# A change to a kernel

A Trainium2 kernel in raw Bass. Each change is traced through the code before it is run; then its result is given, and at the end why.

## The inputs

From the reference program:

~~~python
D_MODEL = 1024
BATCH = 1
SEQ = 512
DEPTH = 1
CONV_W = D_MODEL // 2
N_HEADS = 8
HEAD_DIM = (D_MODEL - CONV_W) // N_HEADS
ATTN_W = N_HEADS * HEAD_DIM
IN_COLS = 3 * CONV_W + 3 * ATTN_W
CONV_K = 3
D_FF = 2816
PLE_DIM = 256
DILATED_PAIRS = ((128, 1), (512, 4), (2048, 16))
BLOCK = 128
EPS = 1e-6
MIX_WIDTH = D_MODEL
A_HEADS = 4
A_DV = MIX_WIDTH // 2 // A_HEADS
A_DK = A_DV // 2
B_HEADS = 4
B_DV = MIX_WIDTH // 2 // B_HEADS
B_DK = B_DV // 2
A_QK = A_HEADS * A_DK
A_V = A_HEADS * A_DV
B_QK = B_HEADS * B_DK
B_V = B_HEADS * B_DV
GLA_RANK = 16
GLA_GATE_TEMP = 16.0
CONV_W_2 = 3
CHUNK = 64
IN_WIDTHS = (2 * A_QK, A_V, A_V, 4 * A_HEADS, B_QK, B_QK, B_V, B_V, 2 * GLA_RANK)
IN_COLS_2 = 2 * A_QK + A_V + A_V + 4 * A_HEADS + B_QK + B_QK + B_V + B_V + 2 * GLA_RANK
_drawn_inputs = setup_inputs
def setup_inputs(seed=0):
    out = dict(first_inputs(seed))
    for name, value in second_inputs(seed + 1).items():
        if name != "x":
            out[name + "_2"] = value
    return out
def setup_inputs(seed=0):
    import zlib
    import numpy as np
    out = dict(_drawn_inputs(seed))
    spreads = {}
    factors = {'conv_b': 7.12,
     'ffn_conv_b': 8.0,
     'g_ple': 6.096,
     'mlstm_conv_b_2': 4.954,
     'mlstm_norm_2': 3.201,
     'gla_b_2': 34.865,
     'ffn_conv_b_2': 6.084,
     'gla_norm_2': 5.644}
    for name, (base, spread) in spreads.items():
        noise = np.random.default_rng([zlib.crc32(name.encode()), seed]).standard_normal(out[name].shape)
        drawn = base * np.exp(spread * noise) if base else spread * noise
        out[name] = __import__('jax').numpy.asarray(drawn.astype(out[name].dtype))
    for name, factor in factors.items():
        out[name] = (out[name] * factor).astype(out[name].dtype)
    return out
~~~

## The kernel

This version passes the check below. Parts that the changes do not touch are left out, as marked.

~~~python
from contextlib import ExitStack
import concourse.bass as bass
from concourse import mybir
F32 = mybir.dt.float32
F32R = mybir.dt.float32r
ALU = mybir.AluOpType
ACT = mybir.ActivationFunctionType
P = 128
T = 512
NT = T // P
D = 1024
DK = D // P
# ... lines 13 to 37 left out
NPRM = _param_columns()
class Stage:
    def __init__(self, sem, base):
        self.sem = sem
# ... lines 42 to 64 left out
def tokens(j, n=1):
    return slice(j * P, (j + n) * P)
def build(nc, dram, out):
    ctx = ExitStack()
    with ctx:
# ... lines 70 to 78 left out
        KB = 1024
        X = put("X", [P, DK, T], F32)
# ... lines 81 to 91 left out
        TMP = put("TMP", [P, 4, T], F32)
        PAD = put("PAD", [P, 2, T + 2], F32)
        ACC = put("ACC", [P, T], F32)
        SQ = put("SQ", [P, 2, T], F32)
        RS = put("RS", [P, T], F32)
        PRM = put("PRM", [P, NPRM], F32)
        CST = put("CST", [P, 3, P], F32)
# ... lines 99 to 109 left out
        IDENT, INVD, BONE = (CST[:, i, :] for i in range(3))
# ... lines 111 to 137 left out
        SG = put("SG", [P, DK, T], F32, S_at + 32 * KB)
        PP = put("PP", [P, DK, T], F32, S_at + 48 * KB)
        GH = put("GH", [P, DK, T], F32R, S_at)
        GL = put("GL", [P, DK, T], F32R, S_at + 16 * KB)
        R = S_at + 32 * KB
        VB = put("VB", [P, NT, CW], F32, R)
        YB = put("YB", [P, H2, T], F32, R + 8 * KB)
        AO = put("AO", [P, NT, CW], F32, R + 16 * KB)
        KQT = put("KQT", [P, 2, 2, T], F32, R + 24 * KB)
        XG = put("XG", [P, 2, T], F32, R + 32 * KB)
# ... lines 148 to 156 left out
        YM = put("YM", [P, H2, T], F32, R + 24 * KB)
# ... lines 158 to 167 left out
        pb = [PS[:, i, :] for i in range(8)]
        def sem(name):
            return ctx.enter_context(nc.semaphore(name))
        def prm(name, i=0, rows=slice(0, P)):
            return PRM[rows, PCOLS[name] + i:PCOLS[name] + i + 1]
# ... lines 173 to 177 left out
        def ge(eng, s, v, more=0):
            if isinstance(s, Stage):
                s, more = s.sem, more + s.base
            eng.wait_ge(s, v + more)
# ... lines 182 to 186 left out
        LOGS = (TMP[:, 0:2, :], AQ[:])
        MINS = (TMP[:, 2:4, :], AK[:])
        DIST = ((TMP[:, 2:4, :], AO[:, 0:2, :]), (TMP[:, 2:4, :], KQT[:, 0, :, :]))
        def near_sums(n):
            k = 2 * (n % 2)
            return TMP[:, k:k + 2, 7 * HD:8 * HD]
        def conv_source(m):
            return pb[CBANK[m]] if m < 2 else TMP[:, m - 2, :]
# ... lines 195 to 199 left out
        MROWS = (PAD[0:8, 1, 0:T], SQ[0:8, 0, :])
        EPS_C, EPS64_C, ONE_C = prm("eps", 0), prm("eps", 1), prm("eps", 2)
# ... lines 202 to 211 left out
        s_ac = sem("s_ac")
        ALL = ("mix", "ffn", "ple", "mix2", "post", "ffn2", "fpost")
        SPLIT = tuple(n for n in ALL if n not in ("post", "fpost"))
        LAST = ("post", "fpost")
        def stages(w, names, per, fewer=()):
            s, counts = sem(f"s_{w}"), [per - (n in fewer) for n in names]
# ... lines 218 to 224 stand in the diff
        s_ms, s_sd, s_rs = stages("ms", ALL, 1), stages("sd", ALL, 1), stages("rs", ALL, 1)
        s_z, s_zsq, s_hms, s_hsd, s_qk = (sem(f"s_{w}") for w in ("z", "zsq", "hms", "hsd", "qk"))
        s_v, s_rc, s_rcd = sem("s_v"), sem("s_rc"), sem("s_rcd")
        s_cuf, s_cx, s_c0, s_yc, s_ycsq, s_ycacc, s_ycms, s_ycsd, s_yn, s_yl = (
            sem(f"s_{w}") for w in ("cuf", "cx", "c0", "yc", "ycsq", "ycacc", "ycms", "ycsd", "yn", "yl"))
        s_s, s_sc, s_nm, s_e, s_pt, s_ptc, s_pv, s_ya, s_yss, s_yan, s_yt, s_yh = (
# ... lines 231 to 236 left out
        s_pin, s_ph, s_pl, s_pgt, s_sg, s_pm, s_ppj, s_pp = (
# ... lines 238 to 254 left out
        STAB = (TMP[:, 2:4, :], STB)
        def state(h, m):
            if h == H2 - 1:
                return PS[:, 4 + m // 3, (m % 3) * (DV + 1):(m % 3 + 1) * (DV + 1)]
            return NUM[:, m, :]
        HSUM, HROOT = (2, 7, 7, 7), (3, 2, 7, 7, 7, 7, 7, 7)
        HTILE = tuple(RQ[:, e % 4, :] for e in range(6)) + (SQ[:, 0, :], SQ[:, 1, :])
        HCOL, CCOL = COL[:, 204:220], COL[:, 220:224]
        CONV = pb[0]
        TBANK = (7, 0, 1, 7, 4, 5, 6, 7)
# ... lines 265 to 270 stand in the diff
                                      "xg", "lm"))
        s_vb, s_aof, s_dd, s_ee, s_lv, s_gs, s_gb, s_sad, s_sao, s_go, s_oc, s_ybq = (
            sem(f"s_{w}") for w in ("vb", "aof", "dd", "ee", "lv", "gs", "gb", "sad", "sao", "go", "oc", "ybq"))
        s_apad, s_a1, s_a3, s_aqk, s_br, s_va, s_zero = (
            sem(f"s_{w}") for w in ("apad", "a1", "a3", "aqk", "br", "va", "zero"))
        s_bc, s_ms2, s_ad, s_w, s_sw, s_mo, s_hb, s_hf, s_hst, s_gn, s_y2t, s_y2h, s_y2l = (
            sem(f"s_{w}") for w in ("bc", "ms2", "ad", "w", "sw", "mo", "hb", "hf", "hst", "gn", "y2t",
# ... lines 278 to 286 left out
        def _(sp):
            def load_x(k):
                sp.dma_start(X[:, k:k + 2, :], dram["x"][:, k:k + 2, :]).then_inc(s_xin[k // 2], 16)
# ... lines 290 to 304 left out
            for k in range(OWN):
                ge(sp, s_x["fpost"], k + 1)
                sp.dma_start(out[:, k, :], X[:, k, :]).then_inc(s_out, 16)
            sp.wait_ge(s_out, 16 * DK)
        @block.gpsimd
        def _(pool):
            def split(u):
# ... lines 312 to 318 left out
                nc.gpsimd.tensor_tensor(WL[:, slot, 0:width], RAW[:, slot, 0:width],
                                        WH[:, slot, 0:width].bitcast(F32), ALU.subtract).then_inc(s_split, 1)
# ... lines 321 to 324 left out
            for half in range(2):
# ... lines 326 to 329 left out
                nc.gpsimd.tensor_tensor(WL[:, 0, c], RAW[:, 0, c], WH[:, 0, c].bitcast(F32), ALU.subtract
                                        ).then_inc(s_split if half else s_first, 1)
            split_range(1, 2)
            ge(pool, s_gl["mix"], DK)
            split_range(2, 3)
            ge(pool, s_acc["mix"], DK)
            split_range(3, UNITS["ffn"][0] + 3)
            ge(pool, s_gl["ffn"], DK)
# ... lines 338 to 343 left out
            for m in range(H2):
                pool.wait_ge(s_y2h, m + 1)
                nc.gpsimd.tensor_tensor(YL[:, H2 + m, :], BR[:, m, :], YH[:, H2 + m, :].bitcast(F32),
                                        ALU.subtract).then_inc(s_y2p, 1)
# ... lines 348 to 350 left out
            for m in range(OWN, DK):
                pool.wait_ge(s_mn, m - OWN + 1)
                nc.gpsimd.tensor_tensor(X[:, m, :], X[:, m, :], MIX2[:, m, :], ALU.add).then_inc(s_xpool, 1)
        @block.tensor
        def _(pe):
# ... lines 356 to 361 left out
            def col_tiles(u, slots, tiles, o, hi, lo, each=None, start=True, stop=True):
                s = u % NS
                for n, k in zip(slots, tiles):
                    if each is not None:
                        ge(pe, each, k + 1)
                    c = tokens(n)
# ... lines 368 to 372 left out
            def side_by_side(u0, banks, hi, lo, each, before):
                for n in range(len(banks)):
                    ready(u0 + n)
                for k in range(DK):
                    if k in before:
                        before[k]()
                    for part, stage in enumerate(each):
                        ge(pe, stage, k + 1)
                        for n, b in enumerate(banks):
                            s = (u0 + n) % NS
                            if part == 0:
                                nc.tensor.matmul(pb[b], WH[:, s, tokens(k)], hi[:, k, :], start=(k == 0), stop=False)
                                nc.tensor.matmul(pb[b], WL[:, s, tokens(k)], hi[:, k, :], start=False, stop=False)
                            else:
                                ins = nc.tensor.matmul(pb[b], WH[:, s, tokens(k)], lo[:, k, :], start=False,
# ... lines 388 to 390 left out
            def row_unit(u, n, hi, lo, banks=(4, 5, 6, 7), each=None, rows=range(NT), handed=None, free=None):
# ... lines 392 to 394 left out
                for t in rows:
                    if free is not None:
                        pe.wait_ge(free, t + 1)
                    for kk in range(2):
                        k = 2 * n + kk
                        c = slice(kk * T, (kk + 1) * T)
                        ins = mm3(pb[banks[t]], hi[:, k, tokens(t)], lo[:, k, tokens(t)], WH[:, s, c], WL[:, s, c],
                                  k == 0, k == DK - 1)
# ... lines 403 to 415 stand in the diff
                for part, src in enumerate((ACC, SQ[:, 1, :])):
                    if part:
                        ge(pe, s_sq[n], DK)
                    for t in range(NT):
                        ins = nc.tensor.matmul(pb[6][:, t:t + 1], src[:, tokens(t)], INVD[:, 0:1],
                                               start=(part == 0 and t == 0), stop=(part == 1 and t == NT - 1),
                                               skip_group_check=True)
                ins.then_inc(s_ms[n].sem, 1)
            def root_broadcast(n):
                for t in range(NT):
# ... lines 426 to 429 left out
                    ins = nc.tensor.matmul(RSP[:, tokens(t)], INVD, DIAG[:, t, :], start=True, stop=True)
                ins.then_inc(s_bcast[n].sem, 1)
            def column_sums(o, src, weights, width):
                for t in range(NT):
                    ins = nc.tensor.matmul(o[:, width * t:width * t + width], src[:, tokens(t)], weights,
                                           start=True, stop=True)
                return ins
            def turned_columns(o, src):
                for t in range(NT):
                    ins = nc.tensor.transpose(o[:, tokens(t)], src[:, tokens(t)], IDENT)
# ... lines 440 to 470 left out
            for tiles in (range(0, 4), range(4, 6), range(6, DK)):
                for u in range(2):
# ... lines 473 to 476 left out
                    ins = col_tiles(u, tiles, tiles, pb[u], AH, AL, s_gl["mix"], tiles[0] == 0, tiles[-1] == DK - 1)
                    if tiles[-1] == DK - 1:
                        ins.then_inc(s_used, 1)
            for n in range(4):
# ... lines 481 to 491 left out
                if n == 0:
                    pe.wait_ge(s_cst, 16)
                    ge(pe, s_acc["mix"], DK)
                    column_sums(pb[2], ACC, INVD[:, 0:1], 1).then_inc(s_ms["mix"].sem, 1)
# ... lines 496 to 562 left out
            for n in range(PAIRS + 2):
# ... lines 564 to 570 left out
                if n == 9:
                    pe.wait_ge(s_ycsp, 1)
                    turned_columns(CONV, TMP[:, 3, :]).then_inc(s_ycb, 1)
# ... lines 574 to 577 left out
                if n == 8:
                    pe.wait_ge(s_ycacc, CK)
                    pe.wait_ge(s_z, 7)
                    column_sums(CONV, ACC, INVD[:, 0:1], 1).then_inc(s_ycms, 1)
# ... lines 582 to 617 left out
            def ffn(f, norm, down, free):
                S, u0 = FS[f], UNITS[f][0]
                def chunk(c, each=None, root=None):
                    for w, s in enumerate((S["pad"], S["up"])):
# ... lines 622 to 625 left out
                        if root is not None and w == 0:
                            statistic(root)
                if f == "ffn2":
                    pe.wait_ge(s_mix, DK)
                    side_by_side(u0, range(4), AH, AL, (s_gh[norm], s_gl[norm]), {DK - 1: lambda: statistic(norm)})
                else:
                    ge(pe, s_x["ffn"], 4)
                    chunk(0, s_gl[norm])
# ... lines 634 to 637 left out
                def down_tile(m):
                    k0 = 0
                    wait(pe, free, 0, 1, m - 1)
                    for q, nt in enumerate(DOWN_TILES):
# ... lines 642 to 652 left out
            ffn("ffn", "ffn", "down", s_x["ple"])
            pe.wait_ge(s_pl, 2)
            for m in range(DK):
# ... lines 656 to 664 left out
                if m == 3:
                    statistic("ple")
            for m in range(DK):
# ... lines 668 to 673 left out
                col_unit(u, pb[m % 2], AH, AL, s_gl["ple"] if m == 0 else None).then_inc(s_used, 1)
            def key_query_unit(name, n, bank):
                u = UNITS[name][0] + n
                ready(u)
                col_unit(u, pb[bank], GH, GL).then_inc(s_used, 1)
            def decay_gates(pair):
                for d in range(2):
                    h = 2 * pair + d
                    nc.tensor.matmul(pb[2 + d], SEL[64:96, h * P:(h + 1) * P], SQ[64:96, 0, :],
                                     start=True, stop=True).then_inc(s_gpr, 1)
            def value_unit(name, n, k, each=None, handed=None, free=None):
                u = UNITS[name][0] + n
# ... lines 686 to 698 stand in the diff
            ge(pe, s_sd["mix2"], 1)
            pe.wait_ge(s_rcd, 2)
            decay_gates(0)
            value_unit("bvb", 0, 2)
            key_query_unit("q0", 0, 1)
            value_unit("bvc", 0, 3, handed=s_vt)
            for n in range(4):
                value_unit("ao", n, n, free=s_vb if n == 0 else None)
            def level_step(n):
# ... lines 708 to 726 left out
                for l, c in ((2, tokens(j)), (1, tokens(j ^ 1)), (0, slice(2 * P, T) if j < 2 else slice(0, 2 * P))):
                    kq = level(l)
                    for hh in range(2):
                        r = slice(hh * HD, (hh + 1) * HD)
                        ins = nc.tensor.matmul(PS[:, 2 + hh, c], kq[r, 0, tokens(j)], kq[r, 1, c],
                                               start=True, stop=True)
                ins.then_inc(s_gb, 1)
            def mix_step(n):
# ... lines 735 to 742 left out
                for hh in range(2):
                    h = 2 * p + hh
                    for i in range(NT):
                        ins = nc.tensor.matmul(PS[:, 6 + hh, tokens(i)], SAB[:, n % 2, hh, tokens(i)],
                                               VB[:, j, h * DV:(h + 1) * DV], start=(i == 0 and j == 0),
                                               stop=(i == NT - 1 and j == NT - 1), skip_group_check=True)
                ins.then_inc(s_go, 1)
            def turn_stack():
# ... lines 751 to 753 left out
                for t in range(NT):
                    ins = nc.tensor.transpose(pb[6][:, tokens(t)], STK[:, tokens(t)], IDENT)
# ... lines 756 to 768 left out
            def half_unit(u, o, half):
# ... lines 770 to 772 left out
                ins = col_tiles(u, ks, ks, o, GH, GL, start=(half == 0), stop=(half == 1))
# ... lines 774 to 805 left out
            for n in range(4):
                u = UNITS["av"][0] + n
                ready(u)
                row_unit(u, n, GH, GL, VBANK, handed=s_vt if n == 3 else None).then_inc(s_used, 1)
# ... lines 810 to 813 left out
            def lstm_scores(n):
# ... lines 815 to 826 left out
                nc.tensor.matmul(pb[2 + n % 2], kh[:, tokens(j)], ql, start=False, stop=True).then_inc(s_ms2, 1)
# ... lines 828 to 857 left out
            def turn_output(n):
# ... lines 859 to 869 left out
                src = YB[:, n, :] if n < H2 else YM[:, n - H2, :]
# ... lines 871 to 916 left out
        def _(act):
# ... lines 918 to 923 left out
            def norm_tile(n, gain, i, per, j, hi, x=None, split=True):
                src = at(X, i, j, per) if x is None else x
                if split:
                    wait(act, s_x[n], i, per, j + 1)
                    A(at(hi, i, j, per), src, ACT.Copy, scale=prm_at(gain, 0, i, per, j)).then_inc(s_gh[n].sem, 1)
                wait(act, s_acc[n], i, per, j - 1)
                A(SQ[:, j % 2, :], src, ACT.Square).then_inc(s_sq[n].sem, 1)
            def root_of_columns(n):
                ge(act, s_ms[n], 1)
                A(RCOL, pb[6][:, 0:NT], ACT.Sqrt, bias=prm("eps", 3), scale=2.0 ** -20).then_inc(s_sd[n].sem, 1)
                ge(act, s_rs[n], 1)
                for t in range(2, NT):
                    A(DIAG[:, t, :], IDENT, ACT.Copy, scale=RCOL[:, t:t + 1]).then_inc(s_adiag[n].sem, 1)
            def norm_root(n, bank=6):
                ge(act, s_ms[n], 1)
                A(RS[:], pb[bank], ACT.Sqrt, bias=EPS_C).then_inc(s_sd[n].sem, 1)
# ... lines 940 to 942 left out
            for k in range(DK):
                if k % 2 == 0:
                    act.wait_ge(s_xin[k // 2], 16)
                A(AH[:, k, :], X[:, k, :], ACT.Copy, scale=prm("g_mix", k)).then_inc(s_gh["mix"].sem, 1)
            for k in range(DK):
                if k >= 2:
                    ge(act, s_acc["mix"], k - 1)
                A(SQ[:, k % 2, :], X[:, k, :], ACT.Square).then_inc(s_sq["mix"].sem, 1)
# ... lines 951 to 953 left out
            A(RS[:], pb[3], ACT.Copy).then_inc(s_sd["mix"].sem, 1)
# ... lines 955 to 980 left out
            for t in range(NT):
                A(V[:, t, :], pb[4 + t], ACT.Copy, scale=RC[:, t:t + 1]).then_inc(s_v, 1)
# ... lines 983 to 988 left out
            def conv_square(j):
# ... lines 990 to 994 left out
                A(SQ[:, j % 2, :], YC[:, j, :], ACT.Square).then_inc(s_ycsq, 1)
            def attention_square(i):
                act.wait_ge(s_ya, PAIRS - i)
                A(TMP[:, 3, :], YA[:, i, :], ACT.Square, accum_out=YS[:, i:i + 1]).then_inc(s_yss, 1)
                act.wait_ge(s_yss, NT - i)
            def conv_high(j):
                act.wait_ge(s_yn, j + 1)
                A(YH[:, j, :], CN[:, j % 2, :], ACT.Copy).then_inc(s_ynh, 1)
# ... lines 1003 to 1008 left out
            def turned(n):
                w = (NT - n % NT) * P
                for hh in range(2):
# ... lines 1012 to 1014 left out
                    A(TURNED[2 * (n % 2) + hh][:, 0:w], pb[4 + hh][:, 0:w], ACT.Copy).then_inc(s_ptc, 1)
# ... lines 1016 to 1074 left out
            for b in range(CK):
                A(YH[:, CK + b, :], pb[4 + b], ACT.Copy, scale=prm("g_oa", b)).then_inc(s_yh, 1)
# ... lines 1077 to 1079 left out
            for m in range(DK):
                ge(act, s_x["ffn"], m + 1)
                A(AH[:, m, :], X[:, m, :], ACT.Copy, scale=prm("g_ffn", m)).then_inc(s_gh["ffn"].sem, 1)
            for m in range(DK):
                if m >= 2:
                    ge(act, s_acc["ffn"], m - 1)
                A(SQ[:, m % 2, :], X[:, m, :], ACT.Square).then_inc(s_sq["ffn"].sem, 1)
            def ffn(f, norm, func, down):
                S = FS[f]
                norm_root(norm)
                def chunk(i, j):
                    wait(act, S["pad"], i, 2, j + 1)
                    wait(act, S["h"], i, 2, j - 1)
                    A(TMP[:, j, :], PAD[:, j, 0:T], ACT.Identity, bias=prm_at("fcb" + sfx, 0, i, 2, j),
                      scale=prm_at("fcw" + sfx, 0, i, 2, j)).then_inc(S["t1"].sem, 1)
                    wait(act, S["t3"], i, 2, j + 1)
                    A(TMP[:, j, :], TMP[:, j, :], func).then_inc(S["act"].sem, 1)
                    wait(act, S["h"], i, 2, j + 1)
                    A(at(SH, i, j, 2), TMP[:, 2 + j, :], ACT.Copy).then_inc(S["sh"].sem, 1)
# ... lines 1099 to 1102 left out
                if f == "ffn":
# ... lines 1104 to 1106 left out
                    for q in range(2):
                        A(PH[:, q, :], PIN[:, q, :], ACT.Copy).then_inc(s_ph, 1)
                def tile(i, j):
                    if f == "ffn":
                        norm_tile("ple", "g_ple", i, 2, j, AH)
                    else:
# ... lines 1113 to 1116 left out
                        A(at(MIX2, i, j, 2), pb[4 + j], ACT.Copy, scale=prm_at("fpost2", 0, i, 2, j)
# ... lines 1118 to 1121 left out
            for m in range(DK):
                if m % 4 == 3:
                    act.wait_ge(s_used, UNITS["pproj"][0] + m // 4 + 1)
                else:
                    act.wait_ge(s_ppj, m - m // 4 + 1)
                A(PP[:, m, :], pb[PBANK[m % 4]], ACT.Copy).then_inc(s_pp, 1)
                if m == 3:
                    norm_root("ple")
                    act.dma_start(SEL[64:96, 0:H2 * P], dram["gla_w"]).then_inc(s_sel, 16)
# ... lines 1131 to 1138 stand in the diff
            act.dma_start(LM[:], dram["masks"]).then_inc(s_lm, 16)
            for d in range(2):
                act.dma_start(SEL[64 * d:64 * d + 40, d * H2 * P:(d + 1) * H2 * P],
                              dram["selectors"][40 * d:40 * d + 40, :]).then_inc(s_zero, 16)
            act.dma_start(NEG[:], dram["negmask"]).then_inc(s_zero, 16)
            def gate_abs(g):
                act.wait_ge(s_gm, g + 1)
                A(LOGS[g // 2][:, g % 2, :], pb[2 + g % 2], ACT.Abs, bias=prm("glab", g)).then_inc(s_gr, 1)
# ... lines 1147 to 1154 left out
            A(ROW[0], SQ[rows, 0, :], ACT.Identity, bias=prm("gib", 0, rows)).then_inc(s_gabs, 1)
            link(A(ROW[1], SQ[32:40, 0, :], ACT.Identity, bias=prm("gfb", 0, slice(32, 40))))
# ... lines 1157 to 1163 left out
            def stack_row():
                act.wait_ge(s_gabs, 2)
                A(STK[32:40, :], ROW[1], ACT.Copy).then_inc(s_stk, 1)
            def gate_columns():
                act.wait_ge(s_stt, 1)
                link(A(CG, pb[6].rearrange("p (t g r) -> p t g r", t=NT, g=4)[:, :, :, 0:8], ACT.Copy))
                A(CG[:, :, 2:4, :], CG[:, :, 2:4, :], ACT.Exp, scale=-1.0).then_inc(s_cols, 1)
            def keys_copied(p):
                act.wait_ge(s_dup, 2 * (p + 1))
                A(KQT[:, p, :, :], PS[:, KQ[p]:KQ[p] + 2, :], ACT.Copy).then_inc(s_kqc, 1)
            def sums_copied(p):
                act.wait_ge(s_xg, 2 * (p + 1))
                A(CUMP, XG[:], ACT.Copy).then_inc(s_xgc, 1)
# ... lines 1177 to 1179 left out
            for t in range(NT):
# ... lines 1181 to 1184 left out
                A(VB[:, t, :], pb[4 + t], ACT.Copy, scale=RC[:, t:t + 1]).then_inc(s_vb, 1)
# ... lines 1186 to 1191 left out
            def conv_first_tap(m):
                dst = (AQ if m < 2 else AK)[:, m % 2, :]
                act.wait_ge(s_apad, m + 1)
                A(dst, conv_source(m), ACT.Identity, bias=prm("mcb", m), scale=prm("mcw", 4 + m)).then_inc(s_a1, 1)
# ... lines 1196 to 1199 left out
            def heads_out(p):
                act.wait_ge(s_go, NT * (p + 1))
                act.wait_ge(s_lv, NL * (p + 1))
                A(YB[:, 2 * p:2 * p + 2, :], PS[:, 6:8, :], ACT.Copy).then_inc(s_oc, 1)
            def far_copied(n):
# ... lines 1205 to 1207 left out
                A(SAB[:, n % 2, :, :], PS[:, 2:4, :], ACT.Copy).then_inc(s_sao, 1)
# ... lines 1209 to 1246 left out
            for d in range(2):
                r, c = slice(64 * d, 64 * d + 40), slice(d * H2 * P, (d + 1) * H2 * P)
                A(SELR[r, c], SEL[r, c], ACT.Copy).then_inc(s_msh.sem, 1)
            link(A(MSTK[:], STK[:], ACT.Copy))
            A(MSTK[0:8, :], MROWS[0], ACT.Copy).then_inc(s_msh.sem, 1)
            A(MSTK[64:72, :], MROWS[1], ACT.Copy).then_inc(s_msh.sem, 1)
            A(SQ[64:72, 1, :], MROWS[1], ACT.Copy).then_inc(s_msh.sem, 1)
            for m in range(4):
                conv_gate(m)
            def score_high(ht):
                for w, src in enumerate((AK, AQ)):
                    act.wait_ge(s_aqk, ht + (3 if w == 0 else 1))
                    A(KQH[ht][:, w, :], src[:, ht, :], ACT.Copy).then_inc(s_kqh.sem, 1)
            act.wait_ge(s_lv, 2 * NL)
            score_high(0)
            A(VA[:, :, :, DV:DV + 1].rearrange("p t h o -> p (t h) o"),
              ONE_C.rearrange("p (a o) -> p a o", a=1).to_broadcast([P, NT * H2, 1]), ACT.Copy).then_inc(s_va, 1)
# ... lines 1264 to 1273 left out
            def high_gated(heads):
                for m in heads:
                    act.wait_ge(s_yg, m + 1)
                    A(YH[:, H2 + m, :], BR[:, m, :], ACT.Copy).then_inc(s_y2h, 1)
            def high_turned(heads):
                for m in heads:
                    act.wait_ge(s_y2t, H2 + m + 1)
                    A(YH[:, m, :], pb[TBANK[H2 + m]], ACT.Copy, scale=prm("mnorm", m)).then_inc(s_y2h, 1)
            def stabilisers_copied(h):
# ... lines 1283 to 1288 left out
                for d in range(2):
                    A(STAB[h % 2][:, d, :], pb[d], ACT.Copy).then_inc(s_bcc, 1)
# ... lines 1291 to 1306 left out
            for n in range(NT * H2 + 1):
                if n < NT * H2:
# ... lines 1309 to 1318 left out
                    for d in range(2):
                        act.wait_ge(s_ad, 2 * n + d + 1)
                        A(WT[:, n % 3, d, tokens(j)], WT[:, n % 3, d, tokens(j)], ACT.Exp).then_inc(s_w, 1)
# ... lines 1322 to 1325 left out
                if n and n % NT == 0 and n < NT * H2:
# ... lines 1327 to 1330 left out
                    for b, c in ((0, 3), (1, 3), (2, 2)):
                        A(NUM[:, 3 * b:3 * b + c, :].rearrange("p q c -> p (q c)"),
                          PS[:, 4 + b, 0:c * (DV + 1)], ACT.Copy).then_inc(s_num, 1)
# ... lines 1334 to 1339 left out
                if n == 7:
                    act.wait_ge(s_ybq, 1)
                    A(BSS[:, 0:8], BSS[:, 0:8], ACT.Sqrt, bias=EPS_C, scale=1.0 / DV)
                    A(BSS[:, 8:16], BSS[:, 8:16], ACT.Sqrt, bias=prm("eps", 4), scale=4.0 / DV).then_inc(s_gn, 1)
# ... lines 1344 to 1349 left out
            for m in range(DK):
                act.wait_ge(s_used, UNITS["wo2"][0] + m + 1)
                norm_tile("post", None, m // 2, 2, m % 2, None, x=pb[m % WB], split=False)
                A(MIX[:, m, :], pb[m % WB], ACT.Copy, scale=prm("post2", m)).then_inc(s_mix, 1)
# ... lines 1354 to 1357 left out
            for m in range(OWN, DK):
                act.wait_ge(s_xpool, m - OWN + 1)
                act.dma_start(out[:, m, :], X[:, m, :]).then_inc(s_out, 16)
        @block.vector
        def _(dve):
# ... lines 1363 to 1368 left out
            def low(n, gain, i, per, j, hi, lo):
                wait(dve, s_gh[n], i, per, j + 1)
                V_.scalar_tensor_tensor(at(lo, i, j, per), at(X, i, j, per), prm_at(gain, 0, i, per, j),
                                        at(hi, i, j, per).bitcast(F32), ALU.mult, ALU.subtract
                                        ).then_inc(s_gl[n].sem, 1)
            def add_square(n, i, per, j):
                wait(dve, s_sq[n], i, per, j + 1)
                if i == 0 and j == 0:
                    V_.tensor_copy(ACC[:], SQ[:, 0, :]).then_inc(s_acc[n].sem, 1)
                else:
                    wait(dve, s_acc[n], i, per, j)
                    V_.tensor_tensor(ACC[:], ACC[:], SQ[:, j % 2, :], ALU.add).then_inc(s_acc[n].sem, 1)
# ... lines 1381 to 1425 left out
            def head_low(e):
                dve.wait_ge(s_qh, e + 1)
                V_.tensor_tensor((KL if e % 2 else QL)[:, e // 2, :], (KT if e % 2 else QT)[:, e // 2, :],
                                 (KH if e % 2 else QH)[:, e // 2, :].bitcast(F32), ALU.subtract).then_inc(s_ql, 1)
# ... lines 1430 to 1439 left out
            def conv_c(j):
                V_.tensor_tensor(TMP[:, 0, :], conv_at(3 * j), RS[:], ALU.mult).then_inc(s_cuf, 1)
            def conv_x(j):
                V_.tensor_tensor(TMP[:, 1, :], conv_at(3 * j + 1), RS[:], ALU.mult).then_inc(s_cuf, 1)
                dve.wait_ge(s_cuf, 3 * j + 2)
                V_.tensor_tensor(PAD[:, 0, 2:T + 2], TMP[:, 0, :], TMP[:, 1, :], ALU.mult).then_inc(s_cx, 1)
# ... lines 1446 to 1453 left out
            def conv_sum(j):
                dve.wait_ge(s_ycsq, j + 1)
                if j == 0:
                    V_.tensor_copy(ACC[:], SQ[:, 0, :]).then_inc(s_ycacc, 1)
                else:
                    dve.wait_ge(s_ycacc, j)
                    V_.tensor_tensor(ACC[:], ACC[:], SQ[:, j % 2, :], ALU.add).then_inc(s_ycacc, 1)
# ... lines 1461 to 1482 left out
            for n in range(PAIRS + 2):
# ... lines 1484 to 1536 left out
                if n == 9:
                    dve.wait_ge(s_ycsd, 1)
                    link(V_.reciprocal(CCOL, CCOL))
                    spread(TMP[:, 3, :], CCOL, NT).then_inc(s_ycsp, 1)
# ... lines 1541 to 1551 left out
                if n in (12, 13, 14, 16):
# ... lines 1553 to 1557 left out
                    V_.tensor_tensor(X[:, EARLY + m, :], X[:, EARLY + m, :], pb[1 - m % 2], ALU.add).then_inc(s_xw, 1)
# ... lines 1559 to 1566 left out
            for b in range(CK):
                dve.wait_ge(s_yh, b + 1)
                V_.scalar_tensor_tensor(YL[:, CK + b, :], pb[4 + b], prm("g_oa", b),
                                        YH[:, CK + b, :].bitcast(F32), ALU.mult, ALU.subtract).then_inc(s_yl, 1)
            for m in range(DK):
# ... lines 1572 to 1577 left out
                V_.tensor_tensor(X[:, m, :], X[:, m, :], pb[WOB[m]], ALU.add).then_inc(s_x["ffn"].sem, 1)
                if m:
                    low("ffn", "g_ffn", (m - 1) // 2, 2, (m - 1) % 2, AH, AL)
            low("ffn", "g_ffn", 3, 2, 1, AH, AL)
            for m in range(DK):
                add_square("ffn", m // 2, 2, m % 2)
            def ffn(f, norm, down):
# ... lines 1585 to 1587 left out
                def up(i, j):
                    wait(dve, s_used, i, 4, u0 + 2 * j + 2)
                    wait(dve, S["sl"], i, 2, j - 1)
                    V_.tensor_tensor(TMP[:, 2 + j, :], pb[2 * ((2 * i + j) % FB) + 1], RS[:], ALU.mult).then_inc(S["up"].sem, 1)
                def chunk(i, j):
# ... lines 1593 to 1599 left out
                    t = TMP[:, j, :]
                    V_.scalar_tensor_tensor(t, PAD[:, j, 1:T + 1], prm_at("fcw" + sfx, FC, i, 2, j), t,
                                            ALU.mult, ALU.add).then_inc(S["ta"].sem, 1)
                    wait(dve, S["ta"], i, 2, j + 1)
                    V_.scalar_tensor_tensor(t, PAD[:, j, 2:T + 2], prm_at("fcw" + sfx, 2 * FC, i, 2, j), t,
                                            ALU.mult, ALU.add).then_inc(S["t3"].sem, 1)
# ... lines 1606 to 1609 left out
                    V_.tensor_tensor(TMP[:, 2 + j, :], TMP[:, j, :], TMP[:, 2 + j, :], ALU.mult
                                     ).then_inc(S["h"].sem, 1)
                    wait(dve, S["sh"], i, 2, j + 1)
                    V_.tensor_tensor(at(SL, i, j, 2), TMP[:, 2 + j, :], at(SH, i, j, 2).bitcast(F32),
                                     ALU.subtract).then_inc(S["sl"].sem, 1)
# ... lines 1615 to 1617 left out
                if f == "ffn":
                    for q in range(2):
                        dve.wait_ge(s_ph, q + 1)
                        V_.tensor_tensor(PL[:, q, :], PIN[:, q, :], PH[:, q, :].bitcast(F32), ALU.subtract
                                         ).then_inc(s_pl, 1)
                def tile(i, j):
                    if f == "ffn":
                        wait(dve, s_used, i, 8, u0 + 4 * (j + 1))
                        V_.tensor_tensor(at(X, i, j, 2), at(X, i, j, 2), pb[4 + j], ALU.add
                                         ).then_inc(s_x["ple"].sem, 1)
                        low("ple", "g_ple", i, 2, j, AH, AL)
                        add_square("ple", i, 2, j)
                    elif i < 3 or j == 0:
                        add_square("fpost", i, 2, j)
                for m in range(DK):
# ... lines 1633 to 1641 stand in the diff
                    dve.wait_ge(s_used, UNITS["pgate"][0] + m + 1)
                    if m >= 2:
                        dve.wait_ge(s_sg, m - 1)
                    V_.tensor_tensor(TMP[:, m % 2, :], pb[m % 2], RS[:], ALU.mult).then_inc(s_pgt, 1)
# ... lines 1646 to 1656 stand in the diff
            dve.wait_ge(s_used, UNITS["small"][0] + 1)
            V_.tensor_tensor(SQ[:, 0, :], pb[1], RS[:], ALU.mult).then_inc(s_row, 1)
            V_.memset(STK[:], 0.0)
            def gate_low(g):
                dve.wait_ge(s_gpr, g + 1)
                V_.tensor_scalar(MINS[g // 2][:, g % 2, :], pb[2 + g % 2], prm("glab", g), 0.0, ALU.add, ALU.min
                                 ).then_inc(s_gm, 1)
            LF, IG, B, BRV = ROW[3], ROW[0], SQ[rows, 1, :], ACC[rows, :]
            CF, CB, MF, MB = STK[rows, :], ROW[1], *MROWS
            def gate_rows(part):
                if part == 0:
                    dve.wait_ge(s_rw8, 1)
                    link(V_.scalar_tensor_tensor(LF, ROW[1], 0.0, ROW[2], ALU.min, ALU.subtract))
                    V_.tensor_tensor_scan(B, LF, LF, 0.0, ALU.add, ALU.min)
                if part == 1:
                    link(V_.tensor_tensor_scan(BRV[:, ::-1], LF[:, ::-1], LF[:, ::-1], 0.0, ALU.add, ALU.min))
                    V_.tensor_tensor(CF, IG, B, ALU.subtract)
                    V_.tensor_tensor(CB, IG, BRV, ALU.subtract).then_inc(s_gabs, 1)
                if part == 2:
# ... lines 1676 to 1678 left out
                    V_.tensor_tensor(STK[64:72, :], B, MF, ALU.add)
                    V_.tensor_tensor(STK[96:104, :], BRV, MB, ALU.add).then_inc(s_stkd, 1)
            def key_projected(name, n, bank):
                dve.wait_ge(s_used, UNITS[name][0] + n + 1)
                V_.tensor_tensor(pb[bank], pb[bank], RS[:], ALU.mult).then_inc(s_dup, 1)
            def query_projected(name, n, bank):
                dve.wait_ge(s_used, UNITS[name][0] + n + 1)
                V_.scalar_tensor_tensor(pb[bank], pb[bank], 0.125, RS[:], ALU.mult, ALU.mult).then_inc(s_dup, 1)
            def cumulated(g):
# ... lines 1688 to 1692 left out
                c, low, log = XG[:, d, :], MINS[p][:, d, :], LOGS[p][:, d, :]
                if d == 0:
                    V_.tensor_tensor_scan(c, low, log, 0.0, ALU.add, ALU.subtract).then_inc(s_xg, 1)
                else:
                    V_.memset(c[:, 0:1], 0.0)
                    V_.tensor_tensor_scan(c[:, 1:T], low[:, 0:T - 1], log[:, 0:T - 1], 0.0,
                                          ALU.add, ALU.subtract).then_inc(s_xg, 1)
# ... lines 1700 to 1706 left out
            def distance(p, l):
# ... lines 1708 to 1714 left out
                V_.tensor_tensor(DIST[p][l % 2].rearrange("p d (n w) -> p (d n) w", w=2 * b), x, ref,
                                 ALU.subtract).then_inc(s_dd, 1)
# ... lines 1717 to 1735 left out
            def conv_tapped(m):
# ... lines 1737 to 1741 left out
                V_.scalar_tensor_tensor(dst[:, 0:T - 1], x[:, 1:T], prm("mcw", 8 + m), dst[:, 0:T - 1],
                                        ALU.mult, ALU.add).then_inc(s_a3, 1)
# ... lines 1744 to 1749 left out
            def near_summed(n):
# ... lines 1751 to 1757 left out
                V_.tensor_reduce(near_sums(n), masked.rearrange("p h (m c) -> p h c m", c=HD),
                                 mybir.AxisListType.X, ALU.add).then_inc(s_nr, 1)
# ... lines 1760 to 1798 left out
            V_.tensor_tensor(MSTK[32:40, :], MROWS[0], MSTK[0:8, :].bitcast(F32), ALU.subtract).then_inc(s_msl.sem, 1)
# ... lines 1800 to 1817 left out
            def exponents(n):
# ... lines 1819 to 1823 left out
                for d in range(2):
                    c = CG[:, j, d, h + H2 * d:h + H2 * d + 1]
                    V_.scalar_tensor_tensor(WT[:, n % 3, d, tokens(j)], STAB[h % 2][:, d, tokens(j)], c, NEG[:, d, :],
                                            ALU.add, ALU.add).then_inc(s_ad, 1)
# ... lines 1828 to 1867 left out
            def state_squares(h):
# ... lines 1869 to 1872 left out
                V_.scalar_tensor_tensor(y, AO[:, :, tokens(h)], 1.0, y, ALU.add, ALU.mult).then_inc(s_ymo, 1)
# ... lines 1874 to 1882 left out
            def low_turned(heads):
                for m in heads:
                    dve.wait_ge(s_y2h, H2 + m + 1)
                    V_.scalar_tensor_tensor(YL[:, m, :], pb[TBANK[H2 + m]], prm("mnorm", m),
                                            YH[:, m, :].bitcast(F32), ALU.mult, ALU.subtract).then_inc(s_y2l, 1)
# ... lines 1888 to 1935 left out
            for m in range(DK):
                dve.wait_ge(s_mix, m + 1)
                link(V_.tensor_tensor(MIX[:, m, :], MIX[:, m, :], RSP, ALU.mult))
                V_.tensor_tensor(X[:, m, :], X[:, m, :], MIX[:, m, :], ALU.add).then_inc(s_x["ffn2"].sem, 1)
# ... lines 1940 to 1948 left out
            for m in range(OWN):
                V_.tensor_tensor(MIX2[:, OWN + m, :], MIX2[:, OWN + m, :], RSP, ALU.mult).then_inc(s_mn, 1)
                link(V_.tensor_tensor(pb[m], MIX2[:, m, :], RSP, ALU.mult))
                V_.tensor_tensor(X[:, m, :], X[:, m, :], pb[m], ALU.add).then_inc(s_x["fpost"].sem, 1)
# ... lines 1953 to 1993 left out
def _layout(np, a):
# ... lines 1995 to 2018 left out
    prm = np.zeros((P, NPRM), np.float32)
# ... lines 2020 to 2024 left out
    for name, src in (("g_mix", "g_mix"), ("g_ffn", "g_ffn"), ("g_ple", "g_ple"), ("pre2", "norm_mix_pre_2"),
                      ("post2", "norm_mix_post_2"), ("fpre2", "norm_ffn_pre_2"), ("fpost2", "norm_ffn_post_2"),
                      ("g_oc", "g_out_conv"), ("g_oa", "g_out_attn"), ("cb", "conv_b"), ("mcb", "mlstm_conv_b_2"),
                      ("fcb", "ffn_conv_b"), ("fcb2", "ffn_conv_b_2"), ("mnorm", "mlstm_norm_2"),
                      ("gnorm", "gla_norm_2")):
        put(name, cols(g(src).reshape(-1)))
    for name, src in (("cw", "conv_w"), ("mcw", "mlstm_conv_w_2"), ("fcw", "ffn_conv_w"), ("fcw2", "ffn_conv_w_2")):
# ... lines 2032 to 2039 left out
def kernel(**inputs):
# ... lines 2041 to 2044 left out
    w, gw, prm = _layout(np, a)
# ... lines 2046 to 2057 left out
~~~

## The check

Each version is built for the chip and then run in the instruction-level simulator with its race detector on. The run must end, and the outputs must be finite and agree with the reference within bounds. A version can fail by a data race, a semaphore race, a deadlock, NaN or inf, wrong values, a read of memory that it has not written, or a refusal by the build. The simulator fills memory that was never written with NaN and refuses most reads of bytes that still belong to an earlier tile.

## Change 1, to the kernel above

~~~diff
--- before.py
+++ after.py
@@ -218,7 +218,7 @@
             return {n: Stage(s, sum(counts[:i])) for i, n in enumerate(names)}
         s_x = stages("x", ("ffn", "ple", "mix2", "ffn2", "fpost"), DK)
         s_gh, s_gl = stages("gh", SPLIT, DK), stages("gl", SPLIT, DK)
-        s_sq, s_acc = stages("sq", ALL, DK), stages("acc", ALL, DK, LAST)
+        s_sq, s_acc = stages("sq", ALL, DK), stages("acc", ALL, DK, LAST + ("mix2",))
         s_diag, s_bcast = stages("diag", LAST, 2), stages("bcast", LAST, 1)
         s_adiag, s_xpool = stages("adiag", LAST, 2), sem("s_xpool")
         RCOL, DIAG, RSP = COL[:, 248:252], RS.rearrange("p (t c) -> p t c", t=NT), pb[7]
@@ -265,6 +265,7 @@
         s_mn = sem("s_mn")
         OWN = 4
         PBANK = (2, 3, 7, 1)
+        SBANK = (4, 5, 2, 3)
         s_mix, s_mix2, s_bcc = sem("s_mix"), sem("s_mix2"), sem("s_bcc")
         (s_sel, s_row, s_rw8, s_gabs, s_stk, s_stt, s_cols, s_dup, s_msk, s_gpr, s_lax, s_xg, s_lm) = (
             sem(f"s_{w}") for w in ("sel", "row", "rw8", "gabs", "stk", "stt", "cols", "dup", "msk", "gpr", "lax",
@@ -403,13 +404,20 @@
                     if handed is not None and t < NT - 1:
                         ins.then_inc(handed, 1)
                 return ins
-            def statistic(n, with_columns=False, bank=6):
+            def statistic(n):
                 ge(pe, s_acc[n], DK)
-                ins = nc.tensor.matmul(pb[bank], INVD, ACC[:], start=True, stop=True)
-                if with_columns:
+                nc.tensor.matmul(pb[6], INVD, ACC[:], start=True, stop=True).then_inc(s_ms[n].sem, 1)
+            def statistic_in_parts(n, bank):
+                for part, src in enumerate((ACC, SQ[:, 1, :])):
+                    if part:
+                        ge(pe, s_sq[n], DK)
+                    else:
+                        ge(pe, s_acc[n], DK - 1)
+                    nc.tensor.matmul(pb[bank], INVD, src[:, 0:T], start=(part == 0), stop=(part == 1))
                     for t in range(NT):
-                        ins = nc.tensor.matmul(pb[bank + 1][:, t:t + 1], ACC[:, tokens(t)], INVD[:, 0:1],
-                                               start=True, stop=True)
+                        ins = nc.tensor.matmul(pb[bank + 1][:, t:t + 1], src[:, tokens(t)], INVD[:, 0:1],
+                                               start=(part == 0 and t == 0), stop=(part == 1 and t == NT - 1),
+                                               skip_group_check=True)
                 ins.then_inc(s_ms[n].sem, 1)
             def root_columns(n):
                 ge(pe, s_acc[n], DK - 1)
@@ -686,13 +694,14 @@
                 ready(u)
                 row_unit(u, k, GH, GL, each=each, handed=handed, free=free).then_inc(s_used, 1)
             ge(pe, s_sd["ple"], 1)
+            ge(pe, s_gl["mix2"], 6)
             for n in range(2):
                 value_unit("bva", n, n, s_gl["mix2"])
             u = UNITS["small"][0]
             ready(u)
             pe.wait_ge(s_pgt, DK)
             col_unit(u, pb[1], GH, GL, s_gl["mix2"]).then_inc(s_used, 1)
-            statistic("mix2", True, bank=2)
+            statistic_in_parts("mix2", 2)
             key_query_unit("k0", 0, 0)
             pe.wait_ge(s_row, 1)
             pe.wait_ge(s_sel, 16)
@@ -1131,8 +1140,12 @@
             for m in range(DK + 2):
                 if m < DK:
                     act.wait_ge(s_pgt, m + 1)
-                    A(SG[:, m, :], TMP[:, m % 2, :], ACT.Sigmoid).then_inc(s_sg, 1)
+                    if m >= 4:
+                        ge(act, s_gl["mix2"], m - 3)
+                    A(pb[SBANK[m % 4]], TMP[:, m % 2, :], ACT.Sigmoid).then_inc(s_sg, 1)
                 if m >= 2:
+                    act.wait_ge(s_pm, 2 * (m - 1))
+                    A(X[:, m - 2, :], pb[SBANK[(m - 2) % 4]], ACT.Copy).then_inc(s_x["mix2"].sem, 1)
                     norm_tile("mix2", "pre2", (m - 2) // 2, 2, m % 2, GH)
             norm_root("mix2", 2)
             A(RC, pb[3][:, 0:NT], ACT.Sqrt, bias=EPS_C).then_inc(s_rcd, 1)
@@ -1633,9 +1646,10 @@
                     tile(m // 2, m % 2)
             ffn("ffn", "ffn", "down")
             norm_reciprocal("ple")
-            def g4(m):
-                low("mix2", "pre2", m // 2, 2, m % 2, GH, GL)
-                add_square("mix2", m // 2, 2, m % 2)
+            def gl_low(m):
+                ge(dve, s_gh["mix2"], m + 1)
+                V_.scalar_tensor_tensor(GL[:, m, :], pb[SBANK[m % 4]], prm("pre2", m), GH[:, m, :].bitcast(F32),
+                                        ALU.mult, ALU.subtract).then_inc(s_gl["mix2"].sem, 1)
             dve.wait_ge(s_pp, DK)
             for m in range(DK + 2):
                 if m < DK:
@@ -1646,11 +1660,14 @@
                 if 1 <= m <= DK:
                     n = m - 1
                     dve.wait_ge(s_sg, n + 1)
-                    V_.tensor_tensor(SG[:, n, :], SG[:, n, :], PP[:, n, :], ALU.mult).then_inc(s_pm, 1)
-                    dve.wait_ge(s_pm, n + 1)
-                    V_.tensor_tensor(X[:, n, :], X[:, n, :], SG[:, n, :], ALU.add).then_inc(s_x["mix2"].sem, 1)
+                    V_.tensor_tensor(pb[SBANK[n % 4]], pb[SBANK[n % 4]], PP[:, n, :], ALU.mult).then_inc(s_pm, 1)
+                    dve.wait_ge(s_pm, 2 * n + 1)
+                    V_.tensor_tensor(pb[SBANK[n % 4]], pb[SBANK[n % 4]], X[:, n, :], ALU.add).then_inc(s_pm, 1)
                 if m >= 2:
-                    g4(m - 2)
+                    gl_low(m - 2)
+                if 2 <= m < DK:
+                    add_square("mix2", (m - 2) // 2, 2, m % 2)
+            add_square("mix2", 3, 2, 0)
             link(V_.memset(PAD[:, :, T + 1:T + 2], 0.0))
             norm_reciprocal("mix2", 2)
             rows = slice(0, 8)
~~~

### Trace

1. Hunks in order.
- `s_acc` stages: "mix2" counts 7, not 8; the bases of later stages drop by one.
- `SBANK = (4, 5, 2, 3)` is new.
- `statistic` loses its columns form. `statistic_in_parts` sums ACC, then SQ[:, 1, :], into banks 2 and 3.
- PE waits `s_gl["mix2"]` 6 before "bva", then calls the new statistic.
- ACT: the sigmoid goes to `pb[SBANK[m % 4]]` with a wait on `s_gl`. ACT then waits `s_pm`, copies the bank to X and increments `s_x["mix2"]`.
- DVE: `g4` becomes `gl_low`, which reads the bank.
- DVE: product and sum are done in place in PSUM with two `s_pm` increments per tile. `add_square` runs for tiles 0 to 6 only.

2. Counts of `s_acc`. `if 2 <= m < DK` gives m = 2..7, so tiles 0..5. `add_square("mix2", 3, 2, 0)` is tile 6. That is 7 increments, equal to DK - 1. `ge(pe, s_acc[n], DK - 1)` asks for 7. The later stages take their bases from `sum(counts[:i])`, so they follow. Other waits on `s_acc["mix2"]` could stand only in omitted lines; none is printed.

3. Counts of `s_pm`. Tile n: the first op brings it to 2n+1, the DVE waits 2n+1, and the second op brings it to 2n+2. ACT at m handles tile m-2 and waits 2(m-1) = 2n+2. First trip m=2: wait 2, tile 0 complete. Middle m=5: wait 8, tile 3. Last m=9: wait 16, tile 7. These agree.

4. Can ACT and DVE block each other?
- DVE trip 2: pgt(2) needs `s_sg` 1. Tile 1 needs `s_sg` 2, given by ACT trip 1. `gl_low(0)` needs `s_gh` 1, given by ACT trip 2. ACT trip 2 needs `s_pgt` 3 (already done by DVE in trip 2) and `s_pm` 2 (trip 1).
- Trip 6: the ACT sigmoid needs `s_gl` 3, from `gl_low(2)` in DVE trip 4. The copy needs `s_pm` 10, from DVE trip 5. The square of tile 4 needs `s_acc` 3, added in DVE trip 4.
- Trip 9: the square of tile 7 needs `s_acc` 6. Tile 5 was added at m=7, so that is met even though tile 6 is added only after the loop.

Every wait points to an earlier trip or an earlier part of the same trip, so no cycle forms.

5. Bank reuse between ACT and DVE. Tile 4 overwrites bank 4 after `ge(act, s_gl["mix2"], m - 3)`, which is 1: `gl_low(0)` has read it. Tile 7 overwrites bank 3 after `s_gl` 4, tile 3's reader. In between, ACT copies tile n's bank after `s_pm` 2n+2, and the DVE returns to that bank only in `gl_low(n)`, after `s_gh` n+1. That increment follows the copy because `norm_tile` waits for `s_x["mix2"]`. The DVE's other PSUM ops meanwhile are in other banks. No same-bank overlap of ACT and DVE is found, not even read against read, which the Trainium skill's PSUM page counts as a collision.

6. First sigmoid writes against earlier PSUM users.
- Banks 4 and 5 held the ffn down tiles. The DVE read them into X with `s_x["ple"]`, and ACT's `norm_tile("ple", ...)` waits on all eight.
- Banks 2 and 3 held pproj tiles, read by ACT into PP. The DVE waits `s_pp` DK before its first `s_pgt`, and the sigmoid waits `s_pgt`.
- pgate writes `pb[m % 2]`, banks 0 and 1, and `statistic("ple")` writes bank 6. SBANK holds neither.

7. PE coming back. "bva" writes banks 4 to 7. The last users of 4 and 5 are tiles 4 and 5, and `ge(pe, s_gl["mix2"], 6)` means `gl_low(5)` is complete. Bank 6 is covered by `ge(pe, s_sd["ple"], 1)`. Bank 7's last reader was a PP copy, before `s_pp` DK. Tiles 6 and 7 stay in banks 2 and 3 while "bva" runs elsewhere. The statistic writes 2 and 3 only after `col_unit(u, pb[1], GH, GL, s_gl["mix2"])`, whose per-tile wait reaches 8, so `gl_low(7)` has read bank 3. The new wait stands after all pgate matmuls in PE order, so it cannot starve what feeds it.

8. Does the interleaved accumulation keep its bits? Bank 2: part 0 starts, part 1 adds. Bank 3: only t=0 of part 0 has start, which clears the bank. t=1..3 then find clear bits and overwrite, and part 1 adds on all four columns. The PSUM page allows exactly this for disjoint columns, and the two groups lie in different banks. `s_ms` goes up after the last matmul, and matmuls complete in order. `skip_group_check` is given for the columns.

9. Contents of SQ[:, 1, :]. The square of tile 7 lands there (j=1), after `s_acc` 6 shows tile 5 was consumed. Part 1 waits `s_sq` 8. ACC plus that square makes eight squares. Who overwrites it next? `B` is SQ[rows, 1, :], written by the DVE after `s_rw8`. `BRV` lies in ACC. Both come after `norm_reciprocal("mix2", 2)`, and the SQ[:, 0, :] write after it multiplies by that RS. Its body is omitted, but the `s_row` product also waits for the small unit, and `norm_root("mix2", 2)` waits `s_ms`. The later rows go through ACT work placed after that root, so the PE has finished reading. SQ[:, 0, :] was last read by the DVE's own tile 6 add.

10. Is X safe now that ACT writes it? ACT overwrites X[:, n, :] after `s_pm` 2n+2, so the DVE sum that read it is done. The DVE's `low("ple")` reads of X fed `s_gl["ple"]`, then pgate and `s_pgt`. ACT's own squares were consumed by `add_square("ple")`. Does `s_x` now suffer from two incrementing engines? The eight "ple" increments were awaited by ACT before its first. The "ffn2" ones come after `s_mix`, which ACT increments much later. The ranges cannot mix.

11. Operands. `V_.tensor_tensor(pb, pb, PP)`, the sum with X, and `gl_low` (bank, GH, pointer scalar) each take one PSUM tensor input, within the PSUM page's limit. Outputs to PSUM are F32 and one bank wide. ACT may write and read PSUM. `GL` is bank × pre2 minus GH, and the bank equals the value copied to X, so the split holds. `src[:, 0:T]` is [128, 512] F32.

12. The region SG used is merely idle now. PP at R+16 KB is reused by AO later. Its last read ends at `s_pm` 15, and ACT has waited 16. RS is overwritten by `norm_root("mix2", 2)` after ACT has seen `s_pgt` 8, so the pgt products have read it.

13. Callers of `statistic`: "ple", `root` and `norm` pass one argument, which fits the new signature. Other callers, if any, are in omitted lines.

14. Weighing. No fault is found in the printed lines. The riskiest new access is the PE's return to banks 4 and 5 while the gate tiles are still in PSUM, closed by `ge(pe, s_gl["mix2"], 6)`. Next is SQ[:, 1, :] serving as the last square, closed by `ge(pe, s_sq[n], DK)`. The forecast is a pass, with leftover risk in unseen waits on `s_acc["mix2"]` or `s_pm`.

Verdict before the run: it passes the check (chance of passing: 86 in 100).

### Result

The version passed the check.

## Why change 1 passed

A near version deadlocked:

~~~text
DeadlockException: Deadlock detected!
simulate(): machine quiescent with 46 timeline(s) still parked — deadlock:
  core 0 I-10626: parked on SemWait { wait: SyncWait { sync_type: semaphore, id: 120, ant_name: Some("s_gh"), wait_mode: sem_ge_imm, wait_value: Some(25), wait_reg: None }, receive_overhead_ns: 7 }
  core 0 I-1193: parked on SemWait { wait: SyncWait { sync_type: semaphore, id: 108, ant_name: Some("s_used"), wait_mode: sem_ge_imm, wait_value: Some(116), wait_reg: None }, receive_overhead_ns: 8 }
[cut]
~~~

From that version to this one:

~~~diff
--- before.py
+++ after.py
@@ -266,4 +266,5 @@
         OWN = 4
         PBANK = (2, 3, 7, 1)
+        SBANK = (4, 5, 2, 3)
         s_mix, s_mix2, s_bcc = sem("s_mix"), sem("s_mix2"), sem("s_bcc")
         (s_sel, s_row, s_rw8, s_gabs, s_stk, s_stt, s_cols, s_dup, s_msk, s_gpr, s_lax, s_xg, s_lm) = (
@@ -694,4 +695,5 @@
                 row_unit(u, k, GH, GL, each=each, handed=handed, free=free).then_inc(s_used, 1)
             ge(pe, s_sd["ple"], 1)
+            ge(pe, s_gl["mix2"], 6)
             for n in range(2):
                 value_unit("bva", n, n, s_gl["mix2"])
@@ -1139,10 +1141,10 @@
                 if m < DK:
                     act.wait_ge(s_pgt, m + 1)
-                    if m >= 2:
-                        ge(act, s_gl["mix2"], m - 1)
-                    A(pb[2 + m % 2], TMP[:, m % 2, :], ACT.Sigmoid).then_inc(s_sg, 1)
+                    if m >= 4:
+                        ge(act, s_gl["mix2"], m - 3)
+                    A(pb[SBANK[m % 4]], TMP[:, m % 2, :], ACT.Sigmoid).then_inc(s_sg, 1)
                 if m >= 2:
                     act.wait_ge(s_pm, 2 * (m - 1))
-                    A(X[:, m - 2, :], pb[2 + m % 2], ACT.Copy).then_inc(s_x["mix2"].sem, 1)
+                    A(X[:, m - 2, :], pb[SBANK[(m - 2) % 4]], ACT.Copy).then_inc(s_x["mix2"].sem, 1)
                     norm_tile("mix2", "pre2", (m - 2) // 2, 2, m % 2, GH)
             norm_root("mix2", 2)
@@ -1647,5 +1649,5 @@
             def gl_low(m):
                 ge(dve, s_gh["mix2"], m + 1)
-                V_.scalar_tensor_tensor(GL[:, m, :], pb[2 + m % 2], prm("pre2", m), GH[:, m, :].bitcast(F32),
+                V_.scalar_tensor_tensor(GL[:, m, :], pb[SBANK[m % 4]], prm("pre2", m), GH[:, m, :].bitcast(F32),
                                         ALU.mult, ALU.subtract).then_inc(s_gl["mix2"].sem, 1)
             dve.wait_ge(s_pp, DK)
@@ -1659,7 +1661,7 @@
                     n = m - 1
                     dve.wait_ge(s_sg, n + 1)
-                    V_.tensor_tensor(pb[2 + n % 2], pb[2 + n % 2], PP[:, n, :], ALU.mult).then_inc(s_pm, 1)
+                    V_.tensor_tensor(pb[SBANK[n % 4]], pb[SBANK[n % 4]], PP[:, n, :], ALU.mult).then_inc(s_pm, 1)
                     dve.wait_ge(s_pm, 2 * n + 1)
-                    V_.tensor_tensor(pb[2 + n % 2], pb[2 + n % 2], X[:, n, :], ALU.add).then_inc(s_pm, 1)
+                    V_.tensor_tensor(pb[SBANK[n % 4]], pb[SBANK[n % 4]], X[:, n, :], ALU.add).then_inc(s_pm, 1)
                 if m >= 2:
                     gl_low(m - 2)
~~~

ACT's gate loop could most easily have broken. The sigmoid of tile m overwrites a PSUM bank and must wait until `gl_low` has read it. But `gl_low(k)` waits for `s_gh`, which ACT gives only in trip k+2, after that trip's sigmoid.

The near version had two banks and `ge(act, s_gl["mix2"], m - 1)`. At m = 2, ACT waits for `gl_low(0)` before running `norm_tile` for tile 0, the only source of the `s_gh` increment that `gl_low(0)` awaits.

The message fits: "mix2" is fourth in `SPLIT`, so its base is 24, and `s_gh` parked at 25 is the first "mix2" wait, likely `gl_low(0)`. The printed part of the message does not show the ACT wait. The `s_used` 116 wait is likely downstream.

With `SBANK` of four banks and `ge(act, s_gl["mix2"], m - 3)`, trip 4 asks for `gl_low(0)`, whose increment came in trip 2. Trip 7 asks for `gl_low(3)`, which needs ACT trip 5. The rule comes from the code: an in-order engine must not wait for work that needs its own later instruction.

Banks 4 and 5 are also written by "bva", and `ge(pe, s_gl["mix2"], 6)` holds PE until `gl_low(5)` has read bank 5. Its removal alone is not run.

On a chip. No chip run of this version is shown, and a pass in the simulator leaves that open.

The trace in hindsight. The forecast was right. Step 4 decided it, by tracing the sigmoid's wait to an earlier trip. Step 5 closed the bank reuse and step 7 the return to banks 4 and 5.

Step 2 is false where it says of other waits on `s_acc["mix2"]` "none is printed". `norm_tile` prints `wait(act, s_acc[n], i, per, j - 1)`, which reaches 6 for tile 7, and `add_square` waits on its own count up to 6. Both stay below the 7 increments.

Steps 7, 9 and 13 rested partly on left-out lines: the per-tile waits of the units, the body of `norm_reciprocal` and other callers of `statistic`. The pass settles in the simulator the doubt over unseen waits on `s_acc["mix2"]` and `s_pm`.

To carry over. When a loop moves a staged value into a few rotating PSUM banks, compare the reuse wait with the trip in which the same engine issues what the last reader needs. Where the reuse wait stands before that instruction in the trip, as here, the bank count must exceed that lag, and the next user of any added bank must be ordered after that bank's last reader.
